# A change to a kernel

A Trainium2 kernel in Tile. Each change is traced through the code before it is run; then its result is given, and at the end why.

## The inputs

From the reference program:

~~~python
D_MODEL = 1024
BATCH = 1
SEQ = 256
DEPTH = 2
GDN_HEADS = 8
GDN_DK = 128
GDN_DV = 128
GDN_QK = GDN_HEADS * GDN_DK
GDN_WIDTH = GDN_HEADS * GDN_DV
GDN_CONV_CH = 2 * GDN_QK + GDN_WIDTH
CONV_WIDTH = 5
CHUNK = 64
DIFF_HEADS = 8
DIFF_DH = 64
DIFF_DV = 2 * DIFF_DH
DIFF_QK = DIFF_HEADS * 2 * DIFF_DH
DIFF_WIDTH = DIFF_HEADS * DIFF_DV
Q_BLOCK = 128
ROPE_THETA = 500000.0
ROPE_DIM = DIFF_DH // 4
EPS = 1e-6
_SEG = (GDN_QK, GDN_QK, GDN_WIDTH, 4 * GDN_HEADS, GDN_WIDTH,
        DIFF_QK, DIFF_QK, DIFF_WIDTH, DIFF_WIDTH, D_MODEL, D_MODEL)
N_IN = sum(_SEG)
SPLIT_IDX = tuple(sum(_SEG[:i + 1]) for i in range(len(_SEG) - 1))
kernel_name = "hybrid_gdn_diffattn_gated_merge_encoder"
_drawn_inputs = setup_inputs
def setup_inputs(seed: int = 0) -> dict:
    key = jax.random.key(seed)
    ks = jax.random.split(key, 16)
    f32 = jnp.float32
    x = jax.random.normal(ks[0], (BATCH, SEQ, D_MODEL), f32)
    positions = (jnp.arange(SEQ, dtype=jnp.int32)[None, :]
                 + jax.random.randint(ks[1], (BATCH, 1), 0, 4096, dtype=jnp.int32))
    norm_w = 1.0 + 0.02 * jax.random.normal(ks[2], (DEPTH, D_MODEL), f32)
    w_in = jax.random.normal(ks[3], (DEPTH, D_MODEL, N_IN), f32) * D_MODEL ** -0.5
    conv_w = jax.random.normal(ks[4], (DEPTH, CONV_WIDTH, GDN_CONV_CH), f32) * CONV_WIDTH ** -0.5
    a_log = jnp.log(jax.random.uniform(ks[5], (DEPTH, 2, GDN_HEADS), f32, 1.0, 16.0))
    dt = jnp.exp(jax.random.uniform(ks[6], (DEPTH, 2, GDN_HEADS), f32, math.log(1e-3), math.log(1e-1)))
    dt_bias = dt + jnp.log(-jnp.expm1(-dt))
    gdn_norm_w = 1.0 + 0.02 * jax.random.normal(ks[7], (DEPTH, GDN_DV), f32)
    diff_lambda = 0.1 * jax.random.normal(ks[8], (DEPTH, 4, DIFF_DH), f32)
    diff_subln_w = 1.0 + 0.02 * jax.random.normal(ks[9], (DEPTH, DIFF_DV), f32)
    w_pa = jax.random.normal(ks[10], (DEPTH, GDN_WIDTH, D_MODEL), f32) * GDN_WIDTH ** -0.5
    w_pb = jax.random.normal(ks[11], (DEPTH, DIFF_WIDTH, D_MODEL), f32) * DIFF_WIDTH ** -0.5
    w_out = jax.random.normal(ks[12], (DEPTH, D_MODEL, D_MODEL), f32) * D_MODEL ** -0.5
    final_norm_w = 1.0 + 0.02 * jax.random.normal(ks[13], (D_MODEL,), f32)
    return {"x": x, "positions": positions, "norm_w": norm_w, "w_in": w_in, "conv_w": conv_w,
            "a_log": a_log, "dt_bias": dt_bias, "gdn_norm_w": gdn_norm_w,
            "diff_lambda": diff_lambda, "diff_subln_w": diff_subln_w, "w_pa": w_pa,
            "w_pb": w_pb, "w_out": w_out, "final_norm_w": final_norm_w}
def setup_inputs(seed=0):
    import zlib
    import numpy as np
    out = dict(_drawn_inputs(seed))
    spreads = {}
    factors = {'norm_w': 2.785,
     'gdn_norm_w': 6.407,
     'diff_lambda': 3.625,
     'diff_subln_w': 8.0,
     'final_norm_w': 2.739}
    for name, (base, spread) in spreads.items():
        noise = np.random.default_rng([zlib.crc32(name.encode()), seed]).standard_normal(out[name].shape)
        drawn = base * np.exp(spread * noise) if base else spread * noise
        out[name] = __import__('jax').numpy.asarray(drawn.astype(out[name].dtype))
    for name, factor in factors.items():
        out[name] = (out[name] * factor).astype(out[name].dtype)
    return out
~~~

## The kernel

This version passes the check below.

~~~python
import math
from contextlib import ExitStack, nullcontext
import concourse.bass as bass
import concourse.tile as tile
from concourse import mybir
from concourse._compat import with_exitstack
F32 = mybir.dt.float32
F32R = mybir.dt.float32r
I32 = mybir.dt.int32
AF = mybir.ActivationFunctionType
ALU = mybir.AluOpType
AX = mybir.AxisListType
PSUM = bass.MemoryType.PSUM
DRAM = bass.MemoryType.DRAM
P = 128
DM = 1024
KT = DM // P
SEQ = 256
NM = SEQ // P
DEPTH = 2
NH = 8
TAPS = 5
DH = 64
RD = 8
EPS = 1e-6
HP = None
WARM = 1
BIG = -1.0e30
INV_FREQ = [
    1.0,
    0.1939227432012558,
    0.03760603070259094,
    0.007292664609849453,
    0.0014142135623842478,
    0.00027424818836152554,
    5.3182957344688475e-05,
    1.0313385246263351e-05,
]
TWO_PI_A = 6.28125
TWO_PI_B = 1.93500518798828125e-3
TWO_PI_C = 2.0 * math.pi - TWO_PI_A - TWO_PI_B
C_QA, C_KA, C_VA, C_AB, C_ZA = 0, 1024, 2048, 3072, 3104
C_QB, C_KB, C_VB, C_ZB, C_GA, C_GB = 4128, 5152, 6176, 7200, 8224, 9248
@with_exitstack
def hybrid_encoder(
    ctx: ExitStack,
    tc: tile.TileContext,
    x: bass.AP,
    positions: bass.AP,
    norm_w: bass.AP,
    w_in: bass.AP,
    conv_w: bass.AP,
    a_log: bass.AP,
    dt_bias: bass.AP,
    gdn_norm_w: bass.AP,
    diff_lambda: bass.AP,
    diff_subln_w: bass.AP,
    w_pa: bass.AP,
    w_pb: bass.AP,
    w_out: bass.AP,
    final_norm_w: bass.AP,
    out: bass.AP,
):
    nc = tc.nc
    V, S, G, T = nc.vector, nc.scalar, nc.gpsimd, nc.tensor
    def pool(name, bufs=1, space=None):
        kw = {} if space is None else {"space": space}
        return ctx.enter_context(tc.tile_pool(name=name, bufs=bufs, **kw))
    const = pool("const")
    wpool = pool("wpool")
    big = pool("big")
    work = pool("work", 2)
    small = pool("small", 2)
    ps_p = pool("ps_p", 4, PSUM)
    ps_c = pool("ps_c", 2, PSUM)
    ps_m = pool("ps_m", 2, PSUM)
    dram = pool("dram", 2, DRAM)
    def bank(name):
        return ps_m.tile([P, 512], F32, tag="m", name=name)
    def banks2(name):
        return [ps_p.tile([P, 512], F32, tag="p", name=f"{name}{i}") for i in range(2)]
    def bank_c(name):
        return ps_c.tile([P, 512], F32, tag="c", name=name)
    def mid(ap, n):
        return ap.unsqueeze(1).to_broadcast([ap.shape[0], n] + list(ap.shape[1:]))
    def last(ap, n):
        return ap.unsqueeze(ap.ndim).to_broadcast(list(ap.shape) + [n])
    mark = {}
    ident = const.tile([P, P], F32, name="ident")
    tri = const.tile([P, 2, P], F32, name="tri")
    G.memset(ident, 1.0)
    G.affine_select(out=ident, in_=ident, compare_op=ALU.is_equal, fill=0.0,
                    base=0, pattern=[[1, P]], channel_multiplier=-1)
    id2 = const.tile([64, 32], F32, name="id2")
    V.tensor_tensor(id2, ident[0:64, 0:32], ident[0:64, 32:64], ALU.add)
    G.memset(tri, 1.0)
    for d, sg in ((0, 1), (1, -1)):
        G.affine_select(out=tri[:, d, :], in_=tri[:, d, :], compare_op=ALU.is_ge,
                        fill=0.0, base=0, pattern=[[sg, P]], channel_multiplier=-sg)
    mhalf = const.tile([P, 16], F32, name="mhalf")
    phalf = const.tile([P, 16], F32, name="phalf")
    G.memset(mhalf, -0.5)
    G.memset(phalf, 0.5)
    pos_i = const.tile([P, NM], I32, name="pos_i")
    with nc.allow_non_contiguous_dma(reason="one position per partition"):
        G.dma_start(out=pos_i, in_=positions.rearrange("o (m p) -> p (o m)", p=P))
    def e4(name, tag):
        return [big.tile([P, NM, 512], F32, tag=tag, name=f"{name}_{i}", bufs=2) for i in range(2)]
    def heads4(ap):
        return ap.rearrange("p (h e) -> p h e", e=P)
    def rsqrt_rows(dst, src, scale, n, power=None):
        pre = small.tile([P, 16], F32, tag="rspre", name="rspre")
        G.tensor_scalar(pre[:, :n], src, scale, EPS, ALU.mult, ALU.add)
        mark["pow"] = G.tensor_tensor(dst, pre[:, :n], (power or mhalf)[:, :n], ALU.pow).ins
    def norm_row(w_row, nm):
        row = work.tile([P, DM], F32, tag="w4c", name=f"wr_{nm}", bufs=3)
        nc.scalar.dma_start(out=row[0:1, :], in_=w_row.unsqueeze(0))
        wb = [bank(f"wb_{nm}{i}") for i in range(2)]
        for i in range(2):
            T.matmul(wb[i], tri[0:1, 0, :], row[0:1, 512 * i : 512 * i + 512], start=True, stop=True)
        return wb
    def norm_weights(w_row, nm):
        wb = work.tile([P, DM], F32, tag="w4c", name=f"wb_{nm}", bufs=3)
        nc.sync.dma_start(out=wb, in_=w_row.partition_broadcast(P))
        return [wb[:, :512], wb[:, 512:]]
    def norm_tiles(nm, m):
        return (work.tile([P, DM], F32, tag="w4c", name=f"h_{nm}{m}", bufs=3),
                small.tile([P, 1], F32, tag="xr", name=f"xr_{nm}{m}"),
                small.tile([P, 2], F32, tag="xss", name=f"xss_{nm}{m}"))
    def norm_factor(xt_, m, h, r, ss, halves_):
        for i in halves_:
            sq = S.activation(h[:, 512 * i : 512 * i + 512], xt_[i][:, m, :], AF.Square,
                              accum_out=ss[:, i : i + 1]).ins
        G.tensor_tensor(r, ss[:, 0:1], ss[:, 1:2], ALU.add)
        rsqrt_rows(r, r, 1.0 / DM, 1)
        return sq
    def normed(xt_, wb, m, nm, after=None):
        h, r, ss = norm_tiles(nm, m)
        sq = norm_factor(xt_, m, h, r, ss, range(2))
        for i in range(2):
            cs = slice(512 * i, 512 * i + 512)
            with behind(after):
                hh = V.scalar_tensor_tensor(h[:, cs], xt_[i][:, m, :], r, wb[i],
                                            ALU.mult, ALU.mult).ins
        mark["norm", m] = sq, hh
        return h
    def split_T(dst, src, m, nm, bank=bank, w=None):
        pt = bank(f"pt_{nm}{m}")
        for j in range(4):
            tr = T.transpose(pt[:, j * P : (j + 1) * P], src[:, j, :], ident).ins
        mark["turn"] = tr
        ptv = pt.rearrange("p (j t) -> p j t", j=4)
        hi = dst[:, 0, :, m * P : (m + 1) * P]
        lo = dst[:, 1, :, m * P : (m + 1) * P]
        if w is None:
            a_ = S.copy(hi, ptv).ins
            mark["split"] = a_, V.tensor_tensor(lo, ptv, hi.bitcast(F32), ALU.subtract).ins
        else:
            S.activation(hi, ptv, AF.Copy, scale=w)
            V.scalar_tensor_tensor(lo, ptv, w, hi.bitcast(F32), ALU.mult, ALU.subtract)
    def pair(nm):
        return [big.tile([P, 2, 4, SEQ], F32R, tag="p8", name=f"{nm}_{i}", bufs=4) for i in range(2)]
    def behind(ins):
        return nullcontext() if ins is None else tc.issue_after(ins)
    def weights(w, c0, n, nm, homes=(None,) * 4, ahead=True, later=None, spare=()):
        for kp in range(4):
            act, dve = (later or {}).get(kp, (None, None))
            with tc.high_priority(offset=HP) if ahead and homes[kp] is None else nullcontext():
                if homes[kp] is not None:
                    hi, lo = homes[kp][:, 0], homes[kp][:, 1]
                else:
                    hi = wpool.tile([P, 2, 512], F32R, tag="hi", name=f"hi_{nm}{kp}", bufs=2)
                    lo = wpool.tile([P, 2, 512], F32R, tag="lo", name=f"lo_{nm}{kp}", bufs=2)
                if kp in spare:
                    raw = work.tile([P, 2, 512], F32, tag="w4a", name=f"raw_{nm}{kp}", bufs=2)
                else:
                    raw = wpool.tile([P, 2, 512], F32, tag="raw", name=f"raw_{nm}{kp}", bufs=3)
                nc.sync.dma_start(
                    out=raw[:, :, :n],
                    in_=w[kp * 256 : (kp + 1) * 256, c0 : c0 + n].rearrange("(k p) c -> p k c", p=P))
                with behind(act):
                    S.copy(hi[:, :, :n], raw[:, :, :n])
                with behind(dve):
                    V.tensor_tensor(lo[:, :, :n], raw[:, :, :n], hi[:, :, :n].bitcast(F32),
                                    ALU.subtract)
            for k in range(2):
                yield 2 * kp + k, hi[:, k, :n], lo[:, k, :n]
    def proj_tm(act, w, c0, n, evac, nm, places=(None,) * 4):
        accs = banks2(f"pp_{nm}")
        for kt, hi, lo in weights(w, c0, n, nm, places):
            for m in range(NM):
                ts_ = slice(m * P, (m + 1) * P)
                o = accs[m][:, :n]
                T.matmul(o, act[kt // 4][:, 0, kt % 4, ts_], hi, start=kt == 0, stop=False)
                T.matmul(o, act[kt // 4][:, 0, kt % 4, ts_], lo, start=False, stop=False)
                mark["proj"] = T.matmul(o, act[kt // 4][:, 1, kt % 4, ts_], hi, start=False,
                                        stop=kt == KT - 1).ins
        for m in range(NM):
            evac(m, accs[m][:, :n])
    def homes(tags, nm):
        for tag, n in tags:
            t_ = big.tile([P, n, 2, 2, 512], F32R, tag=tag, name=f"w{tag}_{nm}")
            for k in range(n):
                yield t_[:, k]
    def proj_by_tile(act, w, c0, evac, nm, places, later=None, turn=None, spare=(), between=None):
        accs = banks2(f"pp_{nm}")
        ws = []
        parts = weights(w, c0, 512, nm, places, ahead=False, later=later, spare=spare)
        if between is None:
            ws.extend(parts)
        for m in range(NM):
            ts_ = slice(m * P, (m + 1) * P)
            o = accs[m]
            for kt in range(KT):
                if len(ws) == kt:
                    if kt == 2:
                        between()
                    ws.append(next(parts))
                hi, lo = ws[kt][1:]
                if kt == 6 and turn and turn(m):
                    mark["proj"] = turn(m)
                ah, al = (act[kt // 4][:, part, kt % 4, ts_] for part in range(2))
                for a_, w_ in ((ah, hi), (ah, lo), (al, hi)):
                    with behind(mark.get("proj")):
                        mark["proj"] = T.matmul(o, a_, w_, start=kt == 0 and a_ is ah and w_ is hi,
                                                stop=kt == KT - 1 and a_ is al).ins
            evac(m, o)
            yield
    def proj_fm(act, w, c0, evac, nm):
        accs = [a.rearrange("p (b t) -> p b t", b=2) for a in banks2(f"pf_{nm}")]
        for kt, hi, lo in weights(w, c0, 512, nm, later=mark.pop("later", None)):
            for b in range(4):
                cs = slice(b * P, (b + 1) * P)
                o = accs[b // 2][:, b % 2, :]
                first = kt == 0 and b % 2 == 0
                done = kt == KT - 1 and b % 2 == 1
                T.matmul(o, hi[:, cs], act[kt // 4][:, 0, kt % 4, :], start=first, stop=False,
                         skip_group_check=True)
                T.matmul(o, hi[:, cs], act[kt // 4][:, 1, kt % 4, :], start=False, stop=False,
                         skip_group_check=True)
                T.matmul(o, lo[:, cs], act[kt // 4][:, 0, kt % 4, :], start=False, stop=done,
                         skip_group_check=True)
        for i in range(2):
            evac(accs[i], 2 * i)
    blk = lambda b: slice(32 * b, 32 * b + 32)
    halves = (slice(0, 64), slice(64, P))
    def silu2(dst, ps):
        S.activation(dst, ps, AF.Tanh, scale=0.5)
        V.scalar_tensor_tensor(dst, dst, 1.0, ps, ALU.add, ALU.mult)
    def srcdst(d, mm):
        return (2 * mm, 2 * mm + 1) if d == 0 else (2 * mm + 1, 2 * mm)
    U_ = big.tile([P, 2, 16, P], F32, name="U_")
    zeros = U_[:, 0, 0:4, :].rearrange("p t i -> p (t i)")
    V.memset(zeros, 0.0)
    idle = bank_c("idle")
    for _ in range(WARM):
        T.matmul(idle, U_[:, 0, 0, :], zeros, start=True, stop=True)
    wb = norm_row(norm_w[0], "n0")
    xt = e4("xt0", "ex")
    xdr = x[0].rearrange("(m p) (i d) -> p i m d", p=P, i=2)
    for m in range(NM):
        for i in range(2):
            nc.sync.dma_start(out=xt[i][:, m, :], in_=xdr[:, i, m, :])
    def prenorm(m, xt_, wb_, l_, after=None):
        h = normed(xt_, wb_, m, f"n{l_}", after)
        for i in range(2):
            split_T(hT[i], heads4(h[:, 512 * i : 512 * i + 512]), m, f"h{l_}{i}", bank_c)
            mark["turn", m, i], mark["split", m, i] = mark["turn"], mark["split"]
    hT = pair("hT0")
    prenorm(0, xt, wb, 0)
    for l in range(DEPTH):
        lam0 = 0.8 - 0.6 * math.exp(-0.3 * l)
        wl = w_in[l]
        vb = e4(f"vb{l}", "ev")
        def evac_v(i):
            def evac(m, ps):
                S.copy(vb[i][:, m, :], ps)
            return evac
        places = list(homes((("A", 1), ("ktm", 1), ("vtm", 1), ("B", 1)), f"vb{l}"))
        later, between = {}, None
        if l == 0:
            def between():
                prenorm(1, xt, wb, 0, mark["split", 0, 1][1])
                for kp in range(1, 4):
                    later[kp] = None, mark["norm", 1][1]
        else:
            later = {0: (None, mark["evac_o", 1, 0]), 1: (mark["norm", 0][0], mark["norm", 0][1]),
                     2: mark["norm", 0], 3: mark["split", 0, 0]}
            mark["later"] = {0: mark["norm", 1], 1: mark["norm", 1]}
        for _ in proj_by_tile(hT, wl, C_VB, evac_v(0), f"vb{l}0", places,
                              later=later, spare=(1, 3), between=between,
                              turn=lambda m: None if m or not l else mark["turn", 1, 0]):
            pass
        if l == 0:
            norms = mark["pow"]
            with tc.issue_after(norms):
                G.memset(U_, 0.0)
            pos_f = const.tile([P, NM], F32, name="pos_f")
            with tc.issue_after(mark["norm", 1][1]):
                V.tensor_copy(pos_f, pos_i)
            freq = const.tile([P, RD], F32, name="freq")
            for i, f in enumerate(INV_FREQ):
                V.memset(freq[:, i : i + 1], f)
            ang = const.tile([P, NM, RD], F32, name="ang")
            for m in range(NM):
                V.tensor_scalar(ang[:, m, :], freq, pos_f[:, m : m + 1], None, ALU.mult)
            turns = const.tile([P, NM, RD], F32, name="turns")
            turns_i = const.tile([P, NM, RD], I32, name="turns_i")
            V.tensor_scalar(turns, ang, 1.0 / (2.0 * math.pi), None, ALU.mult)
            V.tensor_copy(turns_i, turns)
            V.tensor_copy(turns, turns_i)
            for c in (TWO_PI_A, TWO_PI_B, TWO_PI_C):
                V.scalar_tensor_tensor(ang, turns, -c, ang, ALU.mult, ALU.add)
            PI_IN = 3.1415925
            V.tensor_scalar(ang, ang, PI_IN, -PI_IN, ALU.min, ALU.max)
            sin = const.tile([P, NM, RD], F32, name="sin")
            cos = const.tile([P, NM, RD], F32, name="cos")
            ang2 = const.tile([P, NM, RD], F32, name="ang2")
            over = const.tile([P, NM, RD], F32, name="over")
            V.tensor_scalar(ang2, ang, math.pi / 2, None, ALU.add)
            V.tensor_scalar(over, ang2, math.pi, None, ALU.is_gt)
            V.scalar_tensor_tensor(ang2, over, -2.0 * math.pi, ang2, ALU.mult, ALU.add)
            V.tensor_scalar(ang2, ang2, PI_IN, -PI_IN, ALU.min, ALU.max)
        cw_rows = work.tile([TAPS * 24, P], F32, tag="cwr", name=f"cwr{l}", bufs=1)
        nc.sync.dma_start(out=cw_rows, in_=conv_w[l].rearrange("t (b c) -> (t b) c", c=P))
        cw_ps = bank_c(f"cwps{l}")
        T.transpose(cw_ps[:, : TAPS * 24], cw_rows, ident[: TAPS * 24, : TAPS * 24])
        cw = small.tile([P, TAPS, 24], F32, tag="cw", name=f"cw{l}")
        V.tensor_copy(cw.rearrange("p t b -> p (t b)"), cw_ps[:, : TAPS * 24])
        prm = small.tile([P, 2, 16], F32, tag="prm", name=f"prm{l}")
        with tc.issue_after(norms):
            G.dma_start(out=prm[:, 0, :],
                        in_=a_log[l].rearrange("d h -> (d h)").partition_broadcast(P))
        with tc.issue_after(norms):
            G.dma_start(out=prm[:, 1, :],
                        in_=dt_bias[l].rearrange("d h -> (d h)").partition_broadcast(P))
        nega = small.tile([P, 16], F32, tag="nega", name=f"nega{l}")
        S.activation(nega, prm[:, 0, :], AF.Exp)
        V.tensor_scalar(nega, nega, -1.0, None, ALU.mult)
        nw = small.tile([P, 2], F32, tag="nw", name=f"nw{l}")
        with nc.allow_non_contiguous_dma(reason="one weight per partition"):
            with tc.issue_after(norms):
                G.dma_start(out=nw[:, 0:1], in_=gdn_norm_w[l].unsqueeze(1))
            with tc.issue_after(norms):
                G.dma_start(out=nw[:, 1:2], in_=diff_subln_w[l].unsqueeze(1))
        lp = work.tile([P, 4, DH], F32, tag="w2c", name=f"lp{l}", bufs=3)
        with tc.issue_after(norms):
            G.dma_start(out=lp.rearrange("p a b -> p (a b)"),
                        in_=diff_lambda[l].rearrange("a b -> (a b)").partition_broadcast(P))
        lq = work.tile([P, 2, DH], F32, tag="w2c", name=f"lq{l}", bufs=3)
        for i in range(2):
            V.tensor_tensor(lq[:, i, :], lp[:, 2 * i, :], lp[:, 2 * i + 1, :], ALU.mult)
        ls = small.tile([P, 2], F32, tag="ls", name=f"ls{l}")
        V.tensor_reduce(ls, lq, AX.X, ALU.add)
        ls_ = S.activation(ls, ls, AF.Exp).ins
        if l == 0:
            for t_, a_ in ((sin, ang), (cos, ang2)):
                with tc.issue_after(ls_):
                    ls_ = S.activation(t_, a_, AF.Sin).ins
        neglam = small.tile([P, 1], F32, tag="neglam", name=f"neglam{l}")
        V.scalar_tensor_tensor(neglam, ls[:, 1:2], -lam0, ls[:, 0:1], ALU.add, ALU.subtract)
        sqj = work.tile([P, P], F32, tag="sqj", name=f"sqj{l}", bufs=1)
        qkT = [big.tile([P, 2, 4, SEQ], F32, tag="p8", name=f"qkT{l}_{i}", bufs=4) for i in range(2)]
        def qk_part(s_, i):
                def evac_qk(m, ps):
                    st = work.tile([P, 512], F32, tag="w2a", name=f"stg{l}{s_}{i}{m}", bufs=2)
                    S.copy(st, ps)
                    g_ = st.rearrange("p (g e) -> p g e", e=DH)
                    x12 = g_[:, :, 0 : 2 * RD].rearrange("p g (x r) -> p g x r", x=2)
                    both = lambda t_: mid(mid(t_[:, m, :], 2), 8)
                    r4 = small.tile([P, 2, 8, 2, RD], F32, tag="r4", name=f"r4{l}{s_}{i}{m}", bufs=1)
                    V.tensor_tensor(r4[:, 0], x12, both(cos), ALU.mult)
                    V.tensor_tensor(r4[:, 1], x12, both(sin), ALU.mult)
                    V.tensor_tensor(x12[:, :, 0], r4[:, 0, :, 0], r4[:, 1, :, 1], ALU.subtract)
                    V.tensor_tensor(x12[:, :, 1], r4[:, 0, :, 1], r4[:, 1, :, 0], ALU.add)
                    pt = bank(f"qkt{l}{m}{s_}{i}")
                    for b in range(4):
                        T.transpose(pt[:, b * P : (b + 1) * P], st[:, b * P : (b + 1) * P], ident)
                    S.mul(qkT[i][:, s_, :, m * P : (m + 1) * P],
                          pt.rearrange("p (b t) -> p b t", b=4), (DH ** -0.5, 1.0)[s_])
                proj_tm(hT, wl, (C_QB, C_KB)[s_] + 512 * i, 512, evac_qk, f"qk{l}{s_}{i}")
        def vb_part(i):
            proj_tm(hT, wl, C_VB + 512 * i, 512, evac_v(i), f"vb{l}{i}")
        ab = small.tile([P, NM, 32], F32, tag="ab", name=f"ab{l}")
        wab = wpool.tile([P, 2, 512], F32, tag="raw", name=f"wab{l}", bufs=3)
        wab = wab.rearrange("p a b -> p (a b)")[:, : KT * 32].rearrange("p (k c) -> p k c", k=KT)
        nc.sync.dma_start(out=wab, in_=wl[:, C_AB : C_AB + 32].rearrange("(k p) c -> p k c", p=P))
        wabr = wpool.tile([P, 2, 512], F32R, tag="hi", name=f"wabr{l}", bufs=2)
        wabr = wabr.rearrange("p a b -> p (a b)")[:, : KT * 64].rearrange("p (k c) -> p k c", k=KT)
        late = mark["norm", 1] if l else (None, None)
        with behind(late[0]):
            S.copy(wabr[:, :, 0:32], wab)
        with behind(late[1]):
            V.tensor_tensor(wabr[:, :, 32:64], wab, wabr[:, :, 0:32].bitcast(F32), ALU.subtract)
        abp = ps_p.tile([P, 512], F32, tag="p", name=f"abp{l}")
        for kt in range(KT):
            for part in range(2):
                T.matmul(abp[0:64, :SEQ], wabr[:, kt, :], hT[kt // 4][:, part, kt % 4, :],
                         start=kt == 0 and part == 0, stop=kt == KT - 1 and part == 1)
        abT = work.tile([64, SEQ], F32, tag="w2c", name=f"abT{l}", bufs=3)
        S.copy(abT, abp[0:64, :SEQ])
        abq = bank_c(f"abq{l}")
        for m in range(NM):
            T.matmul(abq[:, m * 32 : (m + 1) * 32], abT[:, m * P : (m + 1) * P], id2,
                     start=True, stop=True)
        V.tensor_copy(ab.rearrange("p m c -> p (m c)"), abq[:, :64])
        a_ = small.tile([P, NM, 32], F32, tag="ga_", name=f"ga_{l}")
        V.tensor_scalar(a_[:, :, 0:16], ab[:, :, 0:16], -1.0, None, ALU.mult)
        V.tensor_tensor(a_[:, :, 16:32], ab[:, :, 16:32], mid(prm[:, 1, :], NM), ALU.add)
        e_ = small.tile([P, NM, 40], F32, tag="ge_", name=f"ge_{l}")
        ev = e_[:, :, 0:32]
        V.scalar_tensor_tensor(ev, a_, -1.0, a_, ALU.mult, ALU.min)
        S.activation(ev, ev, AF.Exp)
        V.tensor_scalar(ev, ev, 1.0, None, ALU.add)
        kq = big.tile([P, NH, NM, 2, P], F32, tag="kq", name=f"kq{l}")
        ktm = big.tile([P, NM, NH, P], F32, tag="ktm", name=f"ktm{l}")
        vtm = big.tile([P, NM, NH, P], F32, tag="vtm", name=f"vtm{l}")
        ssk = small.tile([P, NM, NH], F32, tag="ssk", name=f"ssk{l}")
        ssq = small.tile([P, NM, NH], F32, tag="ssq", name=f"ssq{l}")
        nrm = small.tile([P, NM, NH], F32, tag="nrm", name=f"nrm{l}")
        def conv(seg, c_base, slot, g):
            def evac_conv(acc, b0):
                vf = []
                for b in range(2):
                    j4 = b0 + b
                    cb = c_base // P + 4 * g + j4
                    ca = work.tile([P, SEQ], F32, tag="conv", name=f"cv{seg}{l}{g}{j4}", bufs=2)
                    S.activation(ca, acc[:, b, :], AF.Copy, scale=cw[:, 2, cb : cb + 1])
                    for j in (0, 1, 3, 4):
                        sft = j - 2
                        o0, o1 = max(0, -sft), SEQ - max(0, sft)
                        V.scalar_tensor_tensor(ca[:, o0:o1], acc[:, b, o0 + sft : o1 + sft],
                                               cw[:, j, cb : cb + 1], ca[:, o0:o1],
                                               ALU.mult, ALU.add)
                    th = work.tile([P, SEQ], F32, tag="vf", name=f"th{seg}{l}{g}{j4}", bufs=2)
                    S.activation(th, ca, AF.Tanh, scale=0.5)
                    if slot is None:
                        f_ = th.rearrange("p (m t) -> p m t", m=NM)
                    else:
                        f_ = kq[:, 4 * g + j4, :, slot, :]
                    mark["conv"] = V.scalar_tensor_tensor(
                        f_, th.rearrange("p (m t) -> p m t", m=NM), 1.0,
                        ca.rearrange("p (m t) -> p m t", m=NM), ALU.add, ALU.mult).ins
                    vf.append(f_)
                pt = bank_c(f"ct{seg}{l}{g}{b0}")
                ptv = pt.rearrange("p (b m d) -> p b m d", b=2, m=NM)
                for b in range(2):
                    for m in range(NM):
                        T.transpose(ptv[:, b, m, :], vf[b][:, m, :], ident)
                bs = slice(4 * g + b0, 4 * g + b0 + 2)
                if seg == "v":
                    V.tensor_tensor(vtm[:, :, bs, :].rearrange("p m b d -> p b m d"), ptv,
                                    last(nrm[:, :, bs].rearrange("p m b -> p b m"), P), ALU.mult)
                    return
                if seg == "k":
                    S.copy(ktm[:, :, bs, :].rearrange("p m b d -> p b m d"), ptv)
                ss = ssk if seg == "k" else ssq
                for b in range(2):
                    for m in range(NM):
                        hd = 4 * g + b0 + b
                        S.activation(sqj[:, :P], ptv[:, b, m, :], AF.Square,
                                     accum_out=ss[:, m, hd : hd + 1])
            proj_fm(hT, wl, c_base + 512 * g, evac_conv, f"{seg}{l}{g}")
        gdr = dram.tile([NM, 8, 2, P], F32, tag="gdr", name=f"gdr{l}")
        lnc = small.tile([P, 2, NM, NH], F32, tag="lnc", name=f"lnc{l}")
        nE = small.tile([P, 4, NH], F32, tag="nE", name=f"nE{l}")
        E_ = small.tile([P, 4, NH], F32, tag="E_", name=f"E_{l}")
        def log_decays():
            kss = e_[:, :, 32:40]
            V.tensor_scalar(kss, ssk, 4.0 * EPS, None, ALU.add)
            kh = small.tile([P, NM, NH], F32, tag="kh", name=f"kh{l}")
            V.tensor_scalar(kh, kss, 1.0 / 16.0, None, ALU.mult)
            G.tensor_tensor(nrm.rearrange("p m h -> p (m h)"), kh.rearrange("p m h -> p (m h)"),
                            phalf, ALU.pow)
            S.activation(e_, e_, AF.Ln)
            V.scalar_tensor_tensor(ev, a_, 0.0, ev, ALU.max, ALU.add)
            for d in range(2):
                V.scalar_tensor_tensor(lnc[:, d], ev[:, :, d * 8 : d * 8 + 8], -1.0, kss,
                                       ALU.mult, ALU.subtract)
            glog = small.tile([P, NM, 16], F32, tag="glog", name=f"glog{l}")
            V.tensor_tensor(glog, ev[:, :, 16:32], mid(nega, NM), ALU.mult)
            gr_ps = bank_c(f"grps{l}")
            for d in range(2):
                for c in range(NM):
                    dc = 2 * d + c
                    T.matmul(gr_ps[0:8, dc * P : (dc + 1) * P], glog[:, c, d * 8 : d * 8 + 8],
                             tri[:, d, :], start=True, stop=True)
            grow = work.tile([8, 4, P], F32, tag="w2c", name=f"grow{l}", bufs=3)
            V.tensor_copy(grow.rearrange("h c i -> h (c i)"), gr_ps[0:8, :])
            gv = gdr.rearrange("c h d i -> h d c i")
            for d in range(2):
                G.dma_start(out=gv[:, d], in_=grow[:, 2 * d : 2 * d + 2])
            gc_ps = bank_c(f"gcps{l}")
            for dc in range(4):
                T.transpose(gc_ps[:, dc * 8 : dc * 8 + 8], grow[:, dc, :], ident[:8, :8])
            ngc = small.tile([P, 4, NH], F32, tag="ngc", name=f"ngc{l}")
            V.tensor_scalar(ngc, gc_ps[:, :32].rearrange("p (c h) -> p c h", c=4), -1.0, None, ALU.mult)
            S.activation(E_, ngc, AF.Exp, scale=-1.0)
            V.tensor_scalar(nE, E_, -1.0, None, ALU.mult)
            V.tensor_tensor(lnc.rearrange("p d c h -> p (d c) h"), lnc.rearrange("p d c h -> p (d c) h"),
                            ngc, ALU.add)
        A = big.tile([P, 2, NM, 4, P], F32, tag="A", name=f"A{l}")
        B = big.tile([P, NM, NH, 2, P], F32, tag="B", name=f"B{l}")
        kds = small.tile([P, 2, NH], F32, tag="kds", name=f"kds{l}")
        def gram(nm, g, c, slot):
            gp = bank_c(f"{nm}{l}{g}{c}")
            for j4 in range(4):
                kqh = kq[:, 4 * g + j4, c]
                T.matmul(gp[:, j4 * P : (j4 + 1) * P], kqh[:, 0, :], kqh[:, slot, :],
                         start=True, stop=True)
            return heads4(gp)
        def decays(g, c):
            hs4 = slice(4 * g, 4 * g + 4)
            dec = B[:, c, hs4].rearrange("p h d i -> p d h i")
            G.dma_start(out=B[:, c, hs4].rearrange("p h d i -> p (h d i)"),
                        in_=gdr[c, hs4].rearrange("h d i -> (h d i)").partition_broadcast(P))
            end = (P - 1) * (1 - c)
            G.tensor_tensor(kds[:, c, hs4], dec[:, c, :, end], lnc[:, c, c, hs4], ALU.add)
            for d in range(2):
                sg = 1 - 2 * d
                G.affine_select(out=dec[:, d], in_=dec[:, d], compare_op=ALU.is_ge, fill=BIG,
                                base=0, pattern=[[0, 4], [sg, P]], channel_multiplier=-sg)
                for j4 in range(4):
                    h = 4 * g + j4
                    S.activation(dec[:, d, j4, :], dec[:, d, j4, :], AF.Exp,
                                 bias=lnc[:, d, c, h : h + 1])
        def weigh_k(g, c):
            dec = B[:, c, 4 * g : 4 * g + 4].rearrange("p h d i -> p d h i")
            dsum = work.tile([P, 4, P], F32, tag="w2c", name=f"dsum{l}{g}{c}", bufs=3)
            V.tensor_tensor(dsum, dec[:, 0], dec[:, 1], ALU.add)
            V.tensor_tensor(A[:, g, c], gram("kk", g, c, 0), dsum, ALU.mult)
        def weigh_q(g, c):
            bv = B[:, c, 4 * g : 4 * g + 4]
            V.tensor_tensor(bv, gram("kq", g, c, 1).unsqueeze(2).to_broadcast([P, 4, 2, P]), bv, ALU.mult)
        osb = lambda g, c: kq[:, 4 * g : 4 * g + 4, c, 1, :]
        adr = dram.tile([4, 16, 32, 32], F32, tag="adr", name=f"adr{l}")
        udr = dram.tile([2, 4, 2, 16, 32, 32], F32, tag="udr", name=f"udr{l}")
        la, lt, X = (work.tile([P, 32, 32], F32, tag="w4c", name=f"{nm}{l}", bufs=3) for nm in ("la", "lt", "X"))
        tmp = work.tile([P, 256], F32, tag="fstmp", name=f"fstmp{l}", bufs=1)
        def turn_blocks():
            S.activation(kds, kds, AF.Exp)
            Av = A.rearrange("p g c h i -> p (g c h) i")
            for b in range(4):
                G.dma_start(out=adr[b].rearrange("t j i -> j t i"), in_=Av[blk(b), :, blk(b)])
            adv = adr.rearrange("b t j i -> (b t) j i")
            G.dma_start(out=la[0:64], in_=adv)
            G.dma_start(out=lt[64:P], in_=adv)
            G.memset(X, 0.0)
            G.memset(X.rearrange("p c i -> p (c i)")[:, 0:1024:33], 1.0)
        def take_blocks():
            with tc.issue_after(mark["conv"]):
                V.tensor_copy(la[64:P], lt[64:P].rearrange("p j i -> p i j"))
        def substitute(j0, j1):
            for j in range(j0, j1):
                ni, nr = 31 - j, j + 1
                tv = tmp[:, : nr * ni].rearrange("p (c i) -> p c i", c=nr)
                V.tensor_tensor(tv, mid(la[:, j, j + 1 :], nr), last(X[:, :nr, j], ni), ALU.mult)
                V.tensor_tensor(X[:, :nr, j + 1 :], X[:, :nr, j + 1 :], tv, ALU.subtract)
        def spread_blocks():
            V.tensor_copy(lt, X.rearrange("p c i -> p i c"))
            for d in range(2):
                ps_ = slice(64 * d, 64 * d + 64)
                for w, src_ in enumerate((X, lt) if d == 0 else (lt, X)):
                    G.dma_start(out=udr[w, :, :, 8 * d : 8 * d + 8].rearrange("b g t j i -> (b g) (t j i)"),
                                in_=src_[ps_].rearrange("p j i -> p (j i)"))
        tix = lambda d, c, j4: (2 * d + c) * 4 + j4
        flat = lambda ap: ap.rearrange("p b e -> p (b e)")
        every = [(c, j4) for c in range(NM) for j4 in range(4)]
        def in_step(*gens):
            gens = list(gens)
            while gens:
                gens = [g_ for g_ in gens if next(g_, True) is None]
        def merges(g):
            U = U_[:, g]
            T64 = work.tile([P, 16, 64], F32, tag="w4c", name=f"T64{l}{g}", bufs=3)
            G.memset(T64[blk(0), 0:8, 32:64], 0.0)
            G.memset(T64[blk(3), 8:16, 0:32], 0.0)
            for b in range(4):
                co = 32 * (b % 2)
                (nc.sync if g else G).dma_start(out=T64[blk(b), :, co : co + 32],
                            in_=udr[1, b, g].rearrange("t j i -> j t i"))
            yield
            for b in range(4 if g == 0 else 0):
                nc.sync.dma_start(out=U_[blk(b), :, :, blk(b)].rearrange("j g t i -> j (g t) i"),
                            in_=udr[0, b].rearrange("g t j i -> j (g t) i"))
            yield
            v4 = lambda ap: ap.rearrange("p (c h i) -> p c h i", c=NM, h=4)
            y64p = v4(bank_c(f"y64p{l}{g}")[:, :256])
            y64 = work.tile([P, NM, 4, 32], F32, tag="w2c", name=f"y64{l}{g}", bufs=3)
            order = [(c, j4, mm, d) for c, j4 in every for mm in range(2) for d in range(2)]
            order.sort(key=lambda k: k != (0, 0, 1, 1))
            first = mark["proj"] if g == 0 else None
            for n_, (c, j4, mm, d) in enumerate(order):
                b0, b1 = srcdst(d, mm)
                co = 32 * (b0 % 2)
                with behind(first):
                    mm_ = T.matmul(y64p[blk(b1), c, j4, :], A[blk(b0), g, c, j4, blk(b1)],
                                   T64[blk(b0), tix(d, c, j4), co : co + 32], start=True, stop=True)
                if n_ == 0:
                    first = mm_.ins
            S.copy(y64, y64p)
            yield
            zt64 = v4(bank_c(f"zt64{l}{g}")[:, :256])
            z64 = v4(bank_c(f"z64{l}{g}")[:, :256])
            for c, j4 in every:
                for mm in range(2):
                    for d in range(2):
                        b0, b1 = srcdst(d, mm)
                        T.matmul(zt64[blk(b0), c, j4, :], y64[blk(b1), c, j4, :],
                                 U[blk(b1), tix(d, c, j4), blk(b1)], start=True, stop=True)
            for c, j4 in every:
                for d in range(2):
                    b0, b1 = srcdst(d, d)
                    T.matmul(z64[blk(b1), c, j4, :], U[blk(b1), tix(d, c, j4), blk(b1)],
                             y64[blk(b1), c, j4, :], start=True, stop=True)
            for d in range(2):
                td = slice(8 * d, 8 * d + 8)
                fl = lambda z, b: z[blk(b)].rearrange("p c h i -> p (c h) i")
                for mm in range(2):
                    b0, b1 = srcdst(d, mm)
                    S.mul(U[blk(b0), td, blk(b1)], fl(zt64, b0), -1.0)
                b0, b1 = srcdst(d, d)
                co = 32 * (b0 % 2)
                S.mul(T64[blk(b1), td, co : co + 32], fl(z64, b1), -1.0)
            yield
            y128p = v4(bank_c(f"y128p{l}{g}"))
            y128 = work.tile([P, NM, 4, 64], F32, tag="w2c", name=f"y128{l}{g}", bufs=3)
            for c, j4 in every:
                for d in range(2):
                    ha, hb = halves[d], halves[1 - d]
                    T.matmul(y128p[hb, c, j4, :], A[ha, g, c, j4, hb], T64[ha, tix(d, c, j4), :],
                             start=True, stop=True)
            S.copy(y128, y128p)
            yield
            zt128 = v4(bank_c(f"zt128{l}{g}"))
            for c, j4 in every:
                for d in range(2):
                    ha, hb = halves[d], halves[1 - d]
                    T.matmul(zt128[ha, c, j4, :], y128[hb, c, j4, :], U[hb, tix(d, c, j4), hb],
                             start=True, stop=True)
            for d in range(2):
                ha, hb = halves[d], halves[1 - d]
                S.mul(U[ha, 8 * d : 8 * d + 8, hb], zt128[ha].rearrange("p c h i -> p (c h) i"), -1.0)
            yield
        def chunks(g):
            U = U_[:, g]
            h0 = 4 * g
            hs4 = slice(h0, h0 + 4)
            def four(nm, lhs, rhs):
                ps = bank_c(f"{nm}{l}{g}")
                for j4 in range(4):
                    T.matmul(ps[:, j4 * P : (j4 + 1) * P], lhs(j4), rhs(j4), start=True, stop=True)
                return ps
            y1 = [A[:, g, d] for d in range(2)]
            st = [ktm[:, d, hs4, :] for d in range(2)]
            y2 = [vtm[:, 1 - d, hs4, :] for d in range(2)]
            for d in range(2):
                ps = four(f"y1p{d}", lambda j: U[:, tix(d, d, j), :], lambda j: vtm[:, d, h0 + j, :])
                S.copy(flat(y1[d]), ps)
            yield
            for d in range(2):
                G.tensor_tensor(st[d], st[d], last(kds[:, d, hs4], P), ALU.mult)
                ps = four(f"sp{d}", lambda j: st[d][:, j, :], lambda j: y1[d][:, j, :])
                S.copy(flat(st[d]), ps)
            yield
            for d in range(2):
                cs = 1 - d
                ps = four(f"ks{d}", lambda j: kq[:, h0 + j, cs, 0, :], lambda j: st[d][:, j, :])
                for j4 in range(4):
                    V.scalar_tensor_tensor(y2[d][:, j4, :], ps[:, j4 * P : (j4 + 1) * P],
                                           nE[:, 2 * d + cs, h0 + j4 : h0 + j4 + 1],
                                           y2[d][:, j4, :], ALU.mult, ALU.add)
            yield
            for d in range(2):
                cs = 1 - d
                ps = four(f"y2p{d}", lambda j: U[:, tix(d, cs, j), :], lambda j: y2[d][:, j, :])
                S.copy(flat(y2[d]), ps)
                ps = four(f"qs{d}", lambda j: kq[:, h0 + j, cs, 1, :], lambda j: st[d][:, j, :])
                for j4 in range(4):
                    S.activation(osb(g, cs)[:, j4, :], ps[:, j4 * P : (j4 + 1) * P], AF.Copy,
                                 scale=E_[:, 2 * d + cs, h0 + j4 : h0 + j4 + 1])
            yield
            for c in range(NM):
                po = bank_c(f"po{l}{g}{c}")
                for j4 in range(4):
                    for d in range(2):
                        yy = y1[d] if d == c else y2[d]
                        T.matmul(po[:, j4 * P : (j4 + 1) * P], B[:, c, h0 + j4, d, :], yy[:, j4, :],
                                 start=d == 0, stop=d == 1)
                V.tensor_tensor(osb(g, c), heads4(po), osb(g, c), ALU.add)
            yield
        s_all = small.tile([P, NH, 2, NM], F32, tag="s_all", name=f"s_all{l}")
        ssb = small.tile([P, NM, NH], F32, tag="ssb", name=f"ssb{l}")
        ob = e4(f"ob{l}", "eo")
        def head(h):
            es = work.tile([P, 2, NM, SEQ], F32, tag="w4a", name=f"es{l}{h}", bufs=2)
            mx = small.tile([P, 2, NM], F32, tag="mx", name=f"mx{l}{h}")
            sp = banks2(f"sc{l}{h}")
            for qt in range(NM):
                for n in (1, 0):
                    rows = slice(64 * n, 64 * n + 64)
                    with nullcontext() if n else tc.high_priority(offset=HP):
                        mm = T.matmul(sp[n][:, qt * SEQ : (qt + 1) * SEQ],
                                      qkT[h // 4][rows, 0, h % 4, qt * P : (qt + 1) * P],
                                      qkT[h // 4][rows, 1, h % 4, :], start=True, stop=True)
                    if qt or not n:
                        tc.keep_in_program_order(mm)
            for n in range(2):
                spv = sp[n].rearrange("p (q k) -> p q k", q=NM)
                V.tensor_reduce(mx[:, n, :], spv, AX.X, ALU.max, negate=True)
                for qt in range(NM):
                    S.activation(es[:, n, qt, :], spv[:, qt, :], AF.Exp, bias=mx[:, n, qt : qt + 1],
                                 accum_out=s_all[:, h, n, qt : qt + 1])
            cc = small.tile([P, NM], F32, tag="cc", name=f"cc{l}{h}")
            V.reciprocal(cc, s_all[:, h, 1, :])
            V.scalar_tensor_tensor(cc, s_all[:, h, 0, :], neglam, cc, ALU.mult, ALU.mult)
            ap_ = bank(f"at{l}{h}")
            aT = work.tile([P, NM, SEQ], F32, tag="w2a", name=f"aT{l}{h}", bufs=2)
            for qt in range(NM):
                V.scalar_tensor_tensor(es[:, 0, qt, :], es[:, 1, qt, :], cc[:, qt : qt + 1],
                                       es[:, 0, qt, :], ALU.mult, ALU.add)
                for kt in range(NM):
                    T.transpose(ap_[:, kt * SEQ + qt * P : kt * SEQ + (qt + 1) * P],
                                es[:, 0, qt, kt * P : (kt + 1) * P], ident)
            S.copy(aT.rearrange("p k q -> p (k q)"), ap_)
            op_ = bank(f"av{l}{h}")
            for qt in range(NM):
                for kt in range(NM):
                    T.matmul(op_[:, qt * P : (qt + 1) * P], aT[:, kt, qt * P : (qt + 1) * P],
                             vb[h // 4][:, kt, h % 4 * P : h % 4 * P + P], start=kt == 0, stop=kt == NM - 1)
            oh = ob[h // 4][:, :, h % 4 * P : h % 4 * P + P]
            S.copy(oh, op_[:, :SEQ].rearrange("p (q e) -> p q e", q=NM))
            for qt in range(NM):
                S.activation(sqj[:, :P], oh[:, qt, :], AF.Square, accum_out=ssb[:, qt, h : h + 1])
        zb = e4(f"zb{l}", "ex")
        za = [work.tile([P, NM, 512], F32, tag="w4c", name=f"za{l}_{i}", bufs=3) for i in range(2)]
        def z_part(z, c_base, nm, i):
            def evac_z(m, ps):
                silu2(z[i][:, m, :], ps)
            proj_tm(hT, wl, c_base + 512 * i, 512, evac_z, f"{nm}{l}{i}")
        conv("k", C_KA, 0, 0)
        conv("k", C_KA, 0, 1)
        vb_part(1)
        log_decays()
        conv("q", C_QA, 1, 0)
        qk_part(0, 0)
        decays(0, 0)
        weigh_k(0, 0)
        decays(0, 1)
        weigh_k(0, 1)
        decays(1, 0)
        weigh_k(1, 0)
        decays(1, 1)
        weigh_k(1, 1)
        turn_blocks()
        weigh_q(0, 0)
        weigh_q(0, 1)
        conv("q", C_QA, 1, 1)
        take_blocks()
        qk_part(0, 1)
        weigh_q(1, 0)
        weigh_q(1, 1)
        substitute(0, 31)
        spread_blocks()
        conv("v", C_VA, None, 0)
        qk_part(1, 0)
        conv("v", C_VA, None, 1)
        qk_part(1, 1)
        head(0)
        z_part(zb, C_ZB, "zb", 0)
        head(1)
        z_part(zb, C_ZB, "zb", 1)
        head(2)
        head(3)
        z_part(za, C_ZA, "za", 0)
        in_step(merges(0), merges(1))
        head(4)
        head(5)
        in_step(chunks(0), chunks(1))
        z_part(za, C_ZA, "za", 1)
        head(6)
        head(7)
        r0 = small.tile([P, NM, NH], F32, tag="r0", name=f"r0{l}")
        V.reciprocal(r0, s_all[:, :, 0, :].rearrange("p h q -> p q h"))
        rb = small.tile([P, NM, NH], F32, tag="rb", name=f"rb{l}")
        V.tensor_tensor(ssb, ssb, r0, ALU.mult)
        V.tensor_tensor(ssb, ssb, r0, ALU.mult)
        rsqrt_rows(rb.rearrange("p q h -> p (q h)"), ssb.rearrange("p q h -> p (q h)"), 1.0 / P, 16)
        V.scalar_tensor_tensor(rb, rb, 0.5 * (1.0 - lam0), r0, ALU.mult, ALU.mult)
        def gated(o_, z_, r_, nw_, yT, nm):
            for i in range(2):
                for m in range(NM):
                    zv, ov = heads4(z_[i][:, m, :]), o_(i, m)
                    for j in range(4):
                        V.scalar_tensor_tensor(ov[:, j, :], ov[:, j, :],
                                               r_[:, m, 4 * i + j : 4 * i + j + 1],
                                               zv[:, j, :], ALU.mult, ALU.mult)
                    split_T(yT[i], ov, m, f"{nm}{i}", w=nw_)
        ybT = pair(f"ybT{l}")
        gated(lambda i, m: heads4(ob[i][:, m, :]), zb, rb, nw[:, 1:2], ybT, f"yb{l}")
        def gate(c_base, nm, tag):
            gt = e4(nm, tag)
            for i in range(2):
                def evac_g(m, ps, i=i):
                    S.activation(gt[i][:, m, :], ps, AF.Tanh, scale=0.5)
                proj_tm(hT, wl, c_base + 512 * i, 512, evac_g, f"{nm}{i}")
            return gt
        def branch(yT, w_, gt, nm):
            for i in range(2):
                def evac_p(m, ps, i=i):
                    gs = gt[i][:, m, :]
                    V.scalar_tensor_tensor(gs, gs, 1.0, ps, ALU.add, ALU.mult)
                proj_tm(yT, w_, 512 * i, 512, evac_p, f"{nm}{i}")
        gtb = gate(C_GB, f"gb{l}", "ev")
        branch(ybT, w_pb[l], gtb, f"pb{l}")
        gta = gate(C_GA, f"ga{l}", "eo")
        rq2 = small.tile([P, NM, NH], F32, tag="rq2", name=f"rq2{l}")
        rq = small.tile([P, NM, NH], F32, tag="rq", name=f"rq{l}")
        V.tensor_scalar(rq2, ssq, 0.25 * P, EPS * P, ALU.mult, ALU.add)
        G.tensor_tensor(rq.rearrange("p c h -> p (c h)"), rq2.rearrange("p c h -> p (c h)"),
                        mhalf, ALU.pow)
        V.tensor_tensor(rq2, rq, rq, ALU.mult)
        sso = small.tile([P, NM, NH], F32, tag="sso", name=f"sso{l}")
        for m in range(NM):
            for h in range(NH):
                S.activation(sqj[:, :P], osb(h // 4, m)[:, h % 4, :], AF.Square,
                             accum_out=sso[:, m, h : h + 1])
        V.tensor_tensor(sso, sso, rq2, ALU.mult)
        ro = small.tile([P, NM, NH], F32, tag="ro", name=f"ro{l}")
        rsqrt_rows(ro.rearrange("p c h -> p (c h)"), sso.rearrange("p c h -> p (c h)"), 1.0 / P, 16)
        V.scalar_tensor_tensor(ro, ro, 0.5, rq, ALU.mult, ALU.mult)
        yaT = pair(f"yaT{l}")
        gated(osb, za, ro, nw[:, 0:1], yaT, f"ya{l}")
        branch(yaT, w_pa[l], gta, f"pa{l}")
        mT = pair(f"mT{l}")
        for i in range(2):
            for m in range(NM):
                V.tensor_tensor(gta[i][:, m, :], gta[i][:, m, :], gtb[i][:, m, :], ALU.add)
                split_T(mT[i], heads4(gta[i][:, m, :]), m, f"mg{l}{i}")
        xt = e4(f"xt{l + 1}", "ex")
        for i in range(2):
            nc.sync.dma_start(out=xt[i], in_=xdr[:, i])
        def evac_o(i):
            def evac(m, ps):
                xs = xt[i][:, m, :]
                mark["evac_o", i, m] = V.scalar_tensor_tensor(xs, ps, 0.5, xs, ALU.mult, ALU.add).ins
            return evac
        proj_tm(mT, w_out[l], 0, 512, evac_o(0), f"o{l}0",
                [None, None] + list(homes((("ktm", 1), ("vtm", 1)), f"o{l}0")))
        more = l + 1 < DEPTH
        wb = norm_weights(norm_w[l + 1] if more else final_norm_w, f"n{l + 1}")
        o_last = proj_by_tile(mT, w_out[l], 512, evac_o(1), f"o{l}1",
                              list(homes((("kq", 2), ("B", 2)), f"o{l}1")), spare=(1, 3),
                              turn=lambda m: mark["turn", 0, 0] if m and more else None)
        outs = []
        for m in range(NM if not more else 0):
            outs.append(norm_tiles("nf", m))
            h, r, ss = outs[m]
            S.activation(h[:, 512:], xt[0][:, m, :], AF.Square, accum_out=ss[:, 0:1])
            V.tensor_tensor(h[:, :512], xt[0][:, m, :], wb[0], ALU.mult)
        if more:
            hT = pair(f"hT{l + 1}")
            xdr = dram.tile([P, 2, NM, 512], F32, tag="xdr", name=f"xdr{l}")
        for m, _ in enumerate(o_last):
            if more:
                prenorm(m, xt, wb, l + 1)
            else:
                h, r, ss = outs[m]
                hv = h.rearrange("p (i d) -> p i d", i=2)
                norm_factor(xt, m, h, r, ss, (1,))
                S.activation(hv[:, 0], hv[:, 0], AF.Copy, scale=r)
                V.scalar_tensor_tensor(hv[:, 1], xt[1][:, m, :], r, wb[1], ALU.mult, ALU.mult)
                for i in range(2):
                    nc.sync.dma_start(out=out[0, m * P : (m + 1) * P, 512 * i : 512 * i + 512],
                                      in_=hv[:, i])
        if more:
            for i in range(2):
                with behind(mark["pow"] if i else None):
                    G.dma_start(out=xdr[:, i], in_=xt[i])
_INS = ["x", "positions", "norm_w", "w_in", "conv_w", "a_log", "dt_bias", "gdn_norm_w",
        "diff_lambda", "diff_subln_w", "w_pa", "w_pb", "w_out", "final_norm_w"]
def kernel(**inputs):
    import numpy as _np
    import concourse.bacc as _bacc
    from concourse.bass_utils import run_bass_kernel_spmd as _run
    nc = _bacc.Bacc("TRN2", target_bir_lowering=False, num_devices=1)
    arrays, args = {}, []
    for name in _INS:
        a = _np.ascontiguousarray(inputs[name])
        arrays[f"in_{name}_dram"] = a
        args.append(nc.dram_tensor(f"in_{name}_dram", a.shape, mybir.dt.from_np(a.dtype),
                                   kind="ExternalInput").ap())
    args.append(nc.dram_tensor("out_0_dram", (1, SEQ, DM), F32, kind="ExternalOutput").ap())
    with tile.TileContext(nc, schedule_with_timeline_sim=True) as tc:
        hybrid_encoder(tc, *args)
    r = _run(nc, [arrays], core_ids=[0])
    return r.results[0]["out_0_dram"]
~~~

## The check

Each version is built for the chip and then run in the instruction-level simulator with its race detector on. The run must end, and the outputs must be finite and agree with the reference within bounds. A version can fail by a data race, a semaphore race, a deadlock, NaN or inf, wrong values, a read of memory that it has not written, or a refusal by the build. The simulator fills memory that was never written with NaN and refuses most reads of bytes that still belong to an earlier tile. Tile gives a tile its slot at its first write; tiles of one tag take their slots in the order in which the code first writes them, while other ready work may be reordered; a deadlock over slots is found when the kernel is built. The race detector takes semaphore waits and drains, with what follows from them, as order. Queue order serves between TensorE's matmuls and transposes, except in the row-tile case below; on another engine it does not order a compute instruction's write after an earlier compute instruction's read, whatever the distance. It also counts as data races, when nothing orders them, two engines on one PSUM bank and 32-partition quadrant, reads included; two matmuls from different row tiles of one tiling mode into one bank and quadrant; and two Pool instructions in which different Q7 cores both read or both write the same 16 partitions, the cores being counted from each operand's start partition. A wait on an engine's compute instruction covers its earlier compute instructions. Most reads of SBUF or PSUM bytes last written under another tensor's name are refused, padding included.

## Change 1, to the kernel above

~~~diff
--- before.py
+++ after.py
@@ -188,6 +188,25 @@
     def proj_tm(act, w, c0, n, evac, nm, places=(None,) * 4):
         accs = banks2(f"pp_{nm}")
         for kt, hi, lo in weights(w, c0, n, nm, places):
+            if nm[:2] in ("zb", "gb"):
+                for part, w_ in ((0, hi), (0, lo), (1, hi)):
+                    for m, r in ((0, 0), (1, 1), (1, 0), (0, 1)):
+                        rows = halves[r]
+                        mark["proj"] = T.matmul(
+                            accs[m][:, :n], act[kt // 4][rows, part, kt % 4, m * P : (m + 1) * P], w_[rows],
+                            start=kt == 0 and part == 0 and w_ is hi and m == r,
+                            stop=kt == KT - 1 and part == 1 and m != r).ins
+                continue
+            if nm[:2] == "--":
+                for m in range(NM):
+                    for part, w_ in ((0, hi), (0, lo), (1, hi)):
+                        for cols in halves:
+                            mark["proj"] = T.matmul(
+                                accs[m][cols, :n],
+                                act[kt // 4][:, part, kt % 4, m * P + cols.start : m * P + cols.stop], w_,
+                                start=kt == 0 and part == 0 and w_ is hi,
+                                stop=kt == KT - 1 and part == 1).ins
+                continue
             for m in range(NM):
                 ts_ = slice(m * P, (m + 1) * P)
                 o = accs[m][:, :n]
~~~

### Trace

**Step 1. The diff.**
- First new block in `proj_tm`, taken when `nm[:2] in ("zb", "gb")`: each K=128 matmul becomes two K=64 matmuls over `rows = halves[r]`. It reads `act` (hT, tag `p8`) and `hi`/`lo` (tags `hi`, `lo`) on partitions 0-63 or 64-127. It writes `accs[m][:, :n]`, two PSUM tiles of tag `p`, 128 partitions by 512 fp32. It sets `mark["proj"]` and new `start`/`stop` flags.
- Second new block, taken when `nm[:2] == "--"`: a split over output partitions.
- No tile, pool, tag or DMA is added, so space is unchanged.

**Step 2. Which calls enter the blocks?**
`z_part(zb, C_ZB, "zb", i)` passes `f"{nm}{l}{i}"`, giving "zb00", "zb01", "zb10", "zb11". `gate(C_GB, f"gb{l}", "ev")` passes `f"{nm}{i}"`, giving "gb00" to "gb11". That makes eight calls, all with n = 512 and `act = hT`. The first is "zb00", after `head(0)`.
The other names begin "qk", "vb", "za", "ga", "pb", "pa", "o0", "o1". None begins "--", so the second block never emits an instruction.

**Step 3. Shapes and operand legality.**
The stationary operand is `act[kt // 4][rows, part, kt % 4, m*P:(m+1)*P]`, shape [64, 128] F32R. The moving operand is `w_[rows]`, where `w_` is `hi[:, k, :n]`, giving [64, 512] F32R. Both start at partition 0 for r = 0 and at 64 for r = 1. The output is [128, 512] fp32 from partition 0, exactly one 2 KiB bank. The Trainium skill ("TensorE: Matmul & The Clock Gate") states that the row tile follows the operands' start partition, at 0/32/64/96. So r = 0 is row tile 0 and r = 1 is row tile 64, in one 64-row by 128-column mode. Whether float32r is accepted on a 64-row tile, the Trainium skill does not say.

**Step 4. Who writes the bytes read?**
`hT[i][:, 0/1, :, m*P:(m+1)*P]` is written on all 128 partitions by `split_T` in `prenorm` for m = 0 and 1. `hi` comes from `S.copy(hi[:, :, :n], raw[:, :, :n])` and `lo` from the `V.tensor_tensor(... ALU.subtract)`, both over all partitions. Each new read is a partition half of such a tile, under the same name, so every byte has its writer.

**Step 5. Flags, run by hand.** Call `accs[0]` bank a and `accs[1]` bank b.
kt = 0, (part 0, hi):
- #1 (m0, r0): bank a, row tile 0, `start` true since `m == r`.
- #2 (m1, r1): bank b, row tile 64, `start` true.
- #3 (m1, r0): bank b, row tile 0, no start.
- #4 (m0, r1): bank a, row tile 64, no start.

kt = 0, (part 0, lo): #5 bank a tile 0, #6 bank b tile 64, #7 bank b tile 0, #8 bank a tile 64. `w_ is hi` is false, so none has start. (part 1, hi): #9 to #12 follow the same pattern with `part == 0` false.
kt = 4: `act[1]`, index 0, twelve matmuls, no flags.
kt = 7, (part 1, hi): #93 and #94 have `m == r`, no stop. #95 (m1, r0) stops bank b and #96 (m0, r1) stops bank a.
Each bank gets one start on its first write and one stop on its last. The total is 8 × 12 = 96 per call, 48 per bank, against 24 full-K matmuls before.

**Step 6. Is the sum the same?**
For bank a, each kt and each of the three products, r = 0 and r = 1 both appear: (0,0) and (0,1). Bank b has (1,1) and (1,0). The two halves cover the 128 contraction rows once. #1 writes all 128 partitions and 512 columns of bank a, which sets all written-bits, so #4 adds. The same holds for #2 and #3 on bank b. If the writes were ordered, the result would differ only in the order of fp32 additions.

**Step 7. Are writes from the two row tiles into one bank ordered?**
#1 and #2 go to different banks: `banks2` makes two live tiles of tag `p` (4 bufs), each a bank wide. That pair is clean.
#2 and #3 are neighbours on the TensorE queue. Both write `accs[1][:, :512]`, all four quadrants of bank b; #2 comes from row tile 64 and #3 from row tile 0, in the same tiling mode. #4 and #5 do the same on bank a, and #1 and #4 share bank a two instructions apart.
The Trainium skill ("PSUM — Partial Sum Buffer") states that different row tiles cannot access one bank at the same time, that software must synchronise them, and that such a pair was measured to raise a collision error. The check accepts queue order between TensorE instructions except across row tiles.
What order does the code give? The block has only `T.matmul` calls. There is no drain and no semaphore wait on a TensorE result between them. Tile gives two TensorE instructions on one bank of one tile queue order only.

**Step 8. Could a wait through another engine separate #2 from #3?**
That would need #3 to wait on an instruction that itself waited on #2. #3 reads `hT[0][0:64, 0, 0, 128:256]` and `hi[0:64]` of kp = 0. `hT` was finished in `prenorm`. `hi` was written by the `S.copy` that #1 and #2 already needed. That copy may wait on earlier readers of the `hi` slot, which are instructions of an earlier projection (its matmuls and the `V.tensor_tensor(... ALU.subtract)`), not #2. Any wait for bank b's slot falls on #2, the first write.
Could reordered work sit between them? Another matmul placed between #2 and #3 with a wait on ScalarE or VectorE would help only if that wait followed from #2's completion. The only consumer of bank b is `evac_z`, after #95. The release of `hi` for kp = 0 depends on all 24 matmuls of kt = 0 and 1, #3 included. None of these leads from #2 to #3, and the pattern repeats 24 times per call on bank b alone.

**Step 9. Does the earlier row-tile code show how such a pair is kept apart?**
In `head`, `rows = slice(64 * n, 64 * n + 64)` writes `sp[n]`: each row tile has its own bank from `banks2`. The new block alternates banks between some neighbours, but each bank still takes both tiles, with no wait between them.

**Step 10. Remaining places.**
`mark["proj"]` is read in `merges(0)` as `first`. The last `proj_tm` before it is `z_part(za, C_ZA, "za", 0)`, which takes the old path and overwrites the mark. In `proj_by_tile` for "o{l}1", the mark comes from `proj_tm(mT, w_out[l], 0, ...)`, also on the old path. `continue` skips only the old inner loop; `evac(m, accs[m][:, :n])` still runs after the kt loop and reads each bank after its last matmul. The order of first writes on tag `p` is still `accs[0]` (#1) then `accs[1]` (#2), and `hi`/`lo` slots are released after the same kt, so no new slot cycle forms.

**Step 11. Weighing.**
Flags, coverage, reads and slots all close. One fault is present on every schedule: #2 and #3 of "zb00" in layer 0 write bank b, all quadrants, from row tiles 64 and 0 with only queue order between them. A refusal at build of the 64-row float32r form would come earlier, but no printed line supports it. The forecast is that the run fails with a data race, a PSUM bank conflict across row tiles on `pp_zb00`.

Verdict before the run: it fails with a data race (chance of passing: 6 in 100).

### Result

The version failed with a data race.

~~~text
PsumBankConflict: PSUM bank conflict (core 0): PE WRITE(pp_zb000_2147) and the earlier PE WRITE(pp_zb000_2147) both use PSUM bank 2, partitions 0-31, and nothing orders them: the earlier instruction is PE instruction #1013 and engine PE is only synchronized with PE instructions through #1006. PSUM collision: two Tensor Engine matmuls from different row tiles (stationary operands at SBUF partitions 0 and 64, tiling mode 64x128) write the same PSUM bank quadrant (partitions 0-127 and 0-127) without ordering. The PE array runs different row tiles of one tiling mode concurrently; on trn2 this is NRT error 1004 (PSUM_COLLISION) at 4 or more fp32 columns per matmul and silently wrong sums at 1-2 columns.
Prior Instruction I-2155 :  PE Matmult wait:S[DVE_49]>=300 out=[dt.float32@pp_zb000_2147_set:[[512, 128], [1, 512]]] in=[dt.float32r@hi_zb000_2149_set:[[1024, 64], [1, 512]], dt.float32r@hT0_0_112_set:[[2048, 64], [1, 128]]] start_tensor_calc=True stop_tensor_calc=False tile_size=(64, 128) tile_position=(0, 0) 
Current Instruction I-2158 :  PE Matmult out=[dt.float32@pp_zb000_2147_set:[[512, 128], [1, 512]]] in=[dt.float32r@hi_zb000_2149_set+65536:[[1024, 64], [1, 512]], dt.float32r@hT0_0_112_set+131072:[[2048, 64], [1, 128]]] start_tensor_calc=False stop_tensor_calc=False tile_size=(64, 128) tile_position=(64, 0) 
~~~

## Trying a fix

Step 7 found it: I-2155 (row tile 0) and I-2158 (row tile 64) are its #1 and #4 on `accs[0]`, `pp_zb000`, bank 2; PE is synchronized only through #1006, before #1013. Each row tile needs its own bank per `m`, summed before `evac`, in all eight calls.

~~~diff
--- before.py
+++ after.py
@@ -188,4 +188,5 @@
     def proj_tm(act, w, c0, n, evac, nm, places=(None,) * 4):
         accs = banks2(f"pp_{nm}")
+        upper = banks2(f"pq_{nm}") if nm[:2] in ("zb", "gb") else None
         for kt, hi, lo in weights(w, c0, n, nm, places):
             if nm[:2] in ("zb", "gb"):
@@ -194,7 +195,8 @@
                         rows = halves[r]
                         mark["proj"] = T.matmul(
-                            accs[m][:, :n], act[kt // 4][rows, part, kt % 4, m * P : (m + 1) * P], w_[rows],
-                            start=kt == 0 and part == 0 and w_ is hi and m == r,
-                            stop=kt == KT - 1 and part == 1 and m != r).ins
+                            (accs, upper)[r][m][:, :n],
+                            act[kt // 4][rows, part, kt % 4, m * P : (m + 1) * P], w_[rows],
+                            start=kt == 0 and part == 0 and w_ is hi,
+                            stop=kt == KT - 1 and part == 1).ins
                 continue
             if nm[:2] == "--":
@@ -216,5 +218,11 @@
                                         stop=kt == KT - 1).ins
         for m in range(NM):
-            evac(m, accs[m][:, :n])
+            if upper is None:
+                evac(m, accs[m][:, :n])
+            else:
+                both = work.tile([P, 512], F32, tag="w2a", name=f"sum_{nm}{m}", bufs=2)
+                S.copy(both[:, :n], accs[m][:, :n])
+                V.tensor_tensor(both[:, :n], both[:, :n], upper[m][:, :n], ALU.add)
+                evac(m, both[:, :n])
     def homes(tags, nm):
         for tag, n in tags:
~~~

Each bank now takes 24 matmuls from one row tile, with one start and one stop, so queue order serves. The four banks fill tag `p` exactly; PSUM stays at 8 banks. The sum reuses tag `w2a` at its present size, and its one PSUM input suits VectorE. The new risk is a slot cycle with the heads, but evacuation needs no further `p` slot. Only the order of additions changes, so values should stay within bounds. Chance of passing: 88 in 100.

The patched version passed the check.

The run confirms that one PSUM bank per row tile and `m`, all eight calls patched together, clears the check; the version was not run on a chip. The patch cures the fault and keeps the split over `halves`. It gives up free banks: a split call holds all four slots of tag `p`, so the next projection or head waits for its evacuation. The block under `"--"` still emits nothing, and no run tested it.

## Why change 1 failed

The rule stands in the message and in the Trainium skill ("PSUM — Partial Sum Buffer"): different row tiles of one tiling mode may not write one bank and 32-partition quadrant at once, and software must order them. The old loop was safe because its matmuls span all 128 rows.

A chip would be harmed too: that page reports error 1004 from 4 fp32 columns up, and these matmuls write 512 (not run on a chip).

The trace in hindsight. The forecast was right, and step 7 decided it; its "#1 and #4 share bank a" is the reported pair. Step 11 ranked #2 and #3 on bank b as the fault met. The message does not name that pair, so no run confirms a report on it, though the patched version removes it too through `(accs, upper)[r][m]`. Two counts in the trace are loose, and neither carries the verdict. Step 8 makes the release of `hi` for kp = 0 depend on all 24 matmuls of kt = 0 and 1, but only 16 of them read `hi`, #3 included, and the other 8 read `lo`. Step 7's "two instructions apart" for #1 and #4 holds only as two instructions between them: in the code they are three apart. The doubt in steps 3 and 11 is settled for the build: the float32r matmul with `tile_size=(64, 128)` was built and simulated.

To carry over. When a matmul's contraction is split over partition halves, list for each PSUM bank and 32-partition quadrant which row tiles write it. Interleaving a matmul to another bank does not order them; where two row tiles would write one bank and quadrant, give each its own bank and add the partial sums, or put a wait between the writes.
